# A change to a kernel

A Trainium2 kernel in raw Bass. Each change is traced through the code before it is run; then its result is given, and at the end why.

## The inputs

From the reference program:

~~~python
D_MODEL = 1024
BATCH = 1
SEQ = 256
DEPTH = 2
CHUNK = 64
N_MEM = 256
D_MIX = D_MODEL
D_GLA = D_MIX // 2
D_SGU = D_MIX - D_GLA
GLA_HEADS = 4
D_QK = D_GLA // 2
GLA_DK = D_QK // GLA_HEADS
GLA_DV = D_GLA // GLA_HEADS
GATE_RANK = 16
GATE_TEMP = 16.0
SGU_GROUPS = 4
SGU_BLOCK = 128
SGU_CH = D_SGU // SGU_GROUPS
XATTN_HEADS = 4
XATTN_DH = D_MODEL // XATTN_HEADS
N_EXPERTS = 16
N_EXPERT_GROUPS = 4
EXPERTS_PER_GROUP = N_EXPERTS // N_EXPERT_GROUPS
TOP_K = 2
D_EXPERT = D_MODEL // 2
DN_ALPHA = (2.0 * DEPTH) ** 0.25
DN_BETA = (8.0 * DEPTH) ** -0.25
LN_EPS = 1e-5
RMS_EPS = 1e-6
D_IN = 2 * D_QK + 2 * D_GLA + GATE_RANK + 2 * D_SGU
N_EVEN = (DEPTH + 1) // 2
N_ODD = DEPTH // 2
HEAD_DIM = 64
NEG = -1e30
BIG = 1e30
NORM_EPS = 1e-6
N_BUCKETS = 32
MAX_DISTANCE = 1024
N_BIAS_HEADS = 8
NSA_HEADS = 8
NSA_KV_HEADS = 2
NSA_GROUP = NSA_HEADS // NSA_KV_HEADS
CMP_LEN = 32
CMP_STRIDE = 16
CMP_HIDDEN = 256
SLC_BLOCK = 64
SLC_TOPN = 16
NSA_WINDOW = 512
NSA_QBLOCK = 128
def setup_inputs(seed=0):
    out = dict(first_inputs(seed))
    for name, value in second_inputs(seed + 1).items():
        if name != "x":
            out[name + "_2"] = value
    return out
def setup_inputs(seed=0):
    import zlib
    import numpy as np
    out = dict(_drawn_inputs(seed))
    spreads = {}
    factors = {'final_norm_2': 2.877,
     'norm_mix_2': 3.256,
     'nsa_pos_k_2': 8.0,
     'mla_q_norm_2': 6.135,
     'mla_kv_norm_2': 6.065,
     'swa_sinks_2': 8.0}
    for name, (base, spread) in spreads.items():
        noise = np.random.default_rng([zlib.crc32(name.encode()), seed]).standard_normal(out[name].shape)
        drawn = base * np.exp(spread * noise) if base else spread * noise
        out[name] = jnp.asarray(drawn.astype(out[name].dtype))
    for name, factor in factors.items():
        out[name] = (out[name] * factor).astype(out[name].dtype)
    return out
~~~

## The kernel

This version passes the check below. Parts that the changes do not touch are left out, as marked.

~~~python
from contextlib import ExitStack
import numpy as np
import concourse.bass as bass
from concourse import mybir
F32 = mybir.dt.float32
F32R = mybir.dt.float32r
I32 = mybir.dt.int32
ALU = mybir.AluOpType
ACT = mybir.ActivationFunctionType
AX = mybir.AxisListType
P = 128
S = 256
NT = S // P
D = 1024
DC = D // P
# ... lines 16 to 20 left out
GATE_RANK = 16
NEXP = 16
# ... lines 23 to 33 left out
HALF = PIECE // 2
HI_RING = 4
# ... lines 36 to 40 left out
DH = 64
PAIRS = 4
MLA_H = 4
MLA_SCALE = 192.0 ** -0.5
# ... lines 45 to 54 stand in the diff
NLIN_ODD = 4 + 2
NMOE = 3 * NEXP
# ... lines 57 to 69 stand in the diff
                halves += [2 * m, 2 * m + 1]
        base[tag] = len(halves)
        halves += range(2 * first, 2 * (first + NMOE))
    return halves, parts, base
# ... lines 74 to 93 left out
    at, out = 0, {}
# ... lines 95 to 102 left out
PARAM, PARAM_N = layout([
    ("w_alow", 2 * DC * 16), ("w_router", DC * 16), ("router_w_2", DC * 16),
# ... lines 105 to 107 left out
    ("router_b_2", 16), ("ada_b", 2 * ADA_COLS)])
NSA_WINDOW = 512
SWA_WINDOW = 128
def buckets(n):
    d = np.arange(n)
    bounds = [np.ceil(16 * 2.0 ** (3 * k / 8) - 1e-9) for k in range(16)]
    log_part = 15 + np.sum(d[:, None] >= np.array(bounds)[None, :], axis=1)
    return np.where(d < 16, d, np.minimum(log_part, 31))
def constants():
# ... lines 117 to 143 left out
    for k, window in enumerate((NSA_WINDOW, SWA_WINDOW)):
        of = buckets(window)
        for b in range(32):
            n = np.sum((of == b) & (np.arange(window) > t[:, :, None]), axis=2)
# ... lines 148 to 190 left out
        self.eng, self.sem, self.n = eng, sem, 0
# ... lines 192 to 198 left out
def program(nc, weights, ada, cst, prm, vecs, x_in, xT_in, memT_in, out, scratch):
    ctx = ExitStack()
    with ctx:
        def sb(name, *shape):
            return ctx.enter_context(nc.sbuf_tensor(name, [P, *shape], F32))
        def sem(name):
            return ctx.enter_context(nc.semaphore(name))
# ... lines 206 to 210 left out
        hi_plain, hi_ring = halves_view("hi_ring", HI_RING, HALF)
        x, x_as_parts = halves_view("x", NT, D)
        xT, xT_parts = halves_view("xT", DC, S)
        tokens_at = nc.sbuf_base - 4 * DC * S
        oT, oT_parts = halves_view("oT", DC, S)
        mix, mix_parts = halves_view("mix", NT, D)
        consts = sb("consts", CONST_N)
        params = sb("params", PARAM_N)
        work, work_parts = halves_view("work", 14336)
        third = (nc.sbuf_base - 4 * 14336 - tokens_at) // 4 + 2048
        tokens = nc.alloc_sbuf_tensor_at("tokens", [P, 2 * third], F32R, offset=tokens_at)
        mod_rows = sb("mod_rows", 2, D)
        small = sb("small", 560)
        psum = [ctx.enter_context(nc.psum_tensor(f"bank{b}", [P, 512], F32)) for b in range(NBANK)]
        silu_row = sb("silu_row", D)[:, :]
        def cut(t, at, *shape):
            n = int(np.prod(shape))
            ap = t[:, at:at + n]
            if len(shape) == 2:
                return ap.rearrange("p (a b) -> p a b", a=shape[0])
            if len(shape) == 3:
                return ap.rearrange("p (a b c) -> p a b c", a=shape[0], b=shape[1])
            return ap
        def cs(name, *shape):
            return cut(consts, CONST[name][0], *(shape or (CONST[name][1] - CONST[name][0],)))
        def pr(name, *shape):
            return cut(params, PARAM[name][0], *(shape or (PARAM[name][1] - PARAM[name][0],)))
# ... lines 238 to 242 left out
        xv = cut(work, 4096, NT, D)
        GL = 6144
        gqT = cut(work, GL, 2, S)
        gk = cut(work, GL + 512, NT, 256)
        gv = cut(work, GL + 1024, NT, 512)
        gr = cut(work, GL + 2048, NT, 512)
        su = cut(work, GL + 3072, NT, 512)
        sv = cut(work, GL + 4096, NT, 512)
        xqT = cut(work, GL, DC, S)
# ... lines 252 to 257 stand in the diff
        LNV = GL + 5120
        lnv = cut(work, LNV, 2, D)
        mixv = cut(work, LNV, 3, 512)
        EX = GL
# ... lines 262 to 274 left out
        pick, pick_parts = cut(mod_rows[:, 0, :], 0, NT, 2, P), cut(work_parts, 5248, NT, 2 * P)
# ... lines 276 to 279 left out
        src_hi = cut(work_parts, 0, NT, D)
# ... lines 281 to 283 left out
        aS = cut(mix[:, :, :].rearrange("p a b -> p (a b)"), 0, 2, 2, S)
        aP2 = cut(mix[:, :, :].rearrange("p a b -> p (a b)"), 1024, 2, 2, S)
        def aP(u):
# ... lines 287 to 289 left out
            if i == 3:
                return cut(work, 2048, 2, S) if u["name"][1] == "." else xT[:, 0:2, :]
# ... lines 292 to 307 left out
        gate_row = cut(work, MB, D)
        rowbuf = [cut(work, at, 4, UROW) for at in (2048, GL)]
# ... lines 310 to 331 left out
        slot = sm("slot", NT, TOTAL_COLS)
        slot_gate = sm("slot_gate", 3, PER_GROUP)
        control = ctx.enter_context(nc.sbuf_tensor("control", [P, 4 * 4], I32))
        gates = sm("gates", NT, 24)
# ... lines 336 to 346 stand in the diff
        pad_w = cut(work, GL + 3072, 2 * NT, 8, 33)
        R, _n = layout([("A", 32), ("B", 32), ("hi", 16), ("lo", 16), ("8a", 8), ("8b", 8), ("8c", 8), ("2a", 2),
                        ("g", 8), ("a", 8), ("b", 8), ("1", 8), ("2", 8), ("tmp", 32), ("q", 16), ("m", 4)])
        def ro(name, *shape):
# ... lines 351 to 375 left out
        ov_scattered, ov_done = sem("ov_scattered"), sem("ov_done")
# ... lines 377 to 382 left out
        xT_half, first_half = sem("xT_half"), sem("first_half")
        vecs_loaded = sem("vecs_loaded")
        vecs_used = sem("vecs_used")
        var_ready = sem("var_ready")
# ... lines 387 to 393 stand in the diff
        parts_hi, parts_lo = sem("parts_hi"), sem("parts_lo")
        turn_hi, att_hi = sem("turn_hi"), sem("att_hi")
        x_ready = sem("x_ready")
        gla_abs, gla_log, gla_g, gla_kd = sem("gla_abs"), sem("gla_log"), sem("gla_g"), sem("gla_kd")
# ... lines 398 to 412 left out
        def cross_units(tag):
            out = []
            for hp in range(2):
                for T in range(NT):
                    t = slice(T * P, (T + 1) * P)
                    out.append(dict(
                        name=f"{tag}.{hp}.{T}", nk=S, tiles=2, kp=P, bias=None, sink=None, gate=None,
# ... lines 420 to 423 left out
                        first=True, last=True, o=f"{tag}.o.{hp}.{T}", regions=4,
                        halves=[o_[:, 4 * hp:4 * hp + 4, t] for o_ in o_parts]))
            return out
        def pair_units(tag, q, branches, chunk0):
            out = []
            for i in range(PAIRS):
                for T in range(NT):
                    t = slice(T * P, (T + 1) * P)
                    for b, (kf, vf, n, g, biases, sink) in enumerate(branches):
                        nk_ = n or (T + 1) * P
                        tiles = 1 if n else T + 1
                        out.append(dict(
                            name=f"{tag}.{i}.{T}.{b}", nk=nk_, tiles=tiles, kp=min(nk_, P),
                            bias=biases(i, T), sink=sink and sink(i, T),
                            gate=None if g is None else g(i, T),
                            scores=[[(q[:, i, t], kf(i, a)[:, 0:nk_])] for a in range(2)],
                            pv=[(0, a, kt, vf(i, a, kt)) for a in range(2) for kt in range(tiles)],
                            first=b == 0, last=b == len(branches) - 1, o=f"{tag}.o.{i}.{T}",
# ... lines 442 to 468 left out
        def mla_units():
            out = []
            for i in range(2):
                for T in range(NT):
                    t = slice(T * P, (T + 1) * P)
                    n = (T + 1) * P
                    out.append(dict(
                        name=f"mla.{i}.{T}", nk=n, tiles=T + 1, kp=P, sink=None, gate=None,
# ... lines 477 to 481 left out
                        first=True, last=True, o=f"mla.o.{i}.{T}", regions=2,
# ... lines 483 to 500 left out
        def moe_jobs(tag):
# ... lines 502 to 510 left out
            for k in range(NEXP):
                last = k == NEXP - 1
# ... lines 513 to 572 left out
        def _(pe):
            taken = [0]
            release = [0]
            owed = [0]
            def piece():
                m = taken[0]
                taken[0] += 1
                n = 16 * (m // RING + 1)
                pe.wait_ge(slot_full[m % RING], n)
                release[0] += owed[0]
                owed[0] = 2
                return ring[:, m % RING, :]
            def split_piece(name):
                m, n = PARTS[name]
                assert m == taken[0], name
                taken[0] += 1
                pe.wait_ge(lo_ready, n + 2)
                release[0] += owed[0]
                owed[0] = 2
                parts = [Part(name, h) for h in range(2)]
                return [[side(p).rearrange("p (c n) -> p c n", c=DC // 2) for p in parts]
                        for side in (lambda p: p.hi, lambda p: p.lo)]
            def mm(o, lhsT, rhs, start, stop):
                ins = nc.tensor.matmul(o, lhsT, rhs, start=start, stop=stop)
                if release[0] and not stop:
                    ins.then_inc(halves_done, release[0])
# ... lines 599 to 609 left out
            def product(name, parts, fresh=None):
                bank = begin(name)
                for n, (c0, c1, rows, pairs) in enumerate(parts):
                    for k, (a, b) in enumerate(pairs):
                        if fresh and n == 0 and k % 6 == 0:
                            ready(f"{fresh}.{k // 6}")
                        ins = mm(bank[0:rows, c0:c1], a, b, k == 0, k == len(pairs) - 1)
                end(name, ins)
# ... lines 618 to 623 left out
            def columns(w, n=512):
                return w[:, 0:DC * n].rearrange("p (c n) -> p c n", c=DC)
            def natural(name, T, rhs, src=xT, n=512, at=0):
                product(name, [(at, at + n, P, [(src[:, c, T * P:(T + 1) * P], rhs(c)) for c in range(DC)])])
            def transposed(name, cols, src=xT):
                product(name, [(k * S, (k + 1) * S, f(0).shape[-1] if len(f(0).shape) == 2 else P,
                                [(f(c), src[:, c, :]) for c in range(DC)]) for k, f in enumerate(cols)])
            def moving(w, T, at, n, x_parts=x_parts):
                hi, lo = (lambda c, k=k: w[k][c // 4][:, c % 4, at:at + n] for k in range(2))
                t = slice(T * P, (T + 1) * P)
                return [pair for c in range(DC) for pair in ((x_parts[0][:, c, t], hi(c)), (x_parts[0][:, c, t], lo(c)),
                                                             (x_parts[1][:, c, t], hi(c)))]
            def still(w, m, x_parts=x_parts):
                hi, lo = (lambda c, k=k: w[k][c // 4][:, c % 4, m * P:(m + 1) * P] for k in range(2))
                return [pair for c in range(DC) for pair in ((hi(c), x_parts[0][:, c, :]), (lo(c), x_parts[0][:, c, :]),
                                                             (hi(c), x_parts[1][:, c, :]))]
# ... lines 640 to 687 left out
            def turn_rows(tag, src, n, free_now=False):
                names = [f"{tag}.{q}" for q in range(DC // 2)]
                into = [begin(name) for name in names]
                for T in range(NT):
                    pe.wait_ge(x_row, NT * n + T + 1)
                    for q, name in enumerate(names):
                        for j in range(2):
                            ins = nc.tensor.transpose(into[q][:, j * S + T * P:j * S + (T + 1) * P],
                                                      src[:, T, (2 * q + j) * P:(2 * q + j + 1) * P], ident)
                            if free_now and T == q == j == 0:
                                ins.then_inc(halves_done, owed[0])
# ... lines 699 to 733 left out
            def experts(tag):
# ... lines 735 to 764 left out
                def split(j, h):
                    part = Half(tag, j, h)
                    pe.wait_ge(lo_ready, part.n)
                    return part.hi, part.lo
# ... lines 769 to 790 left out
                def down(k, halves=(0, 1)):
# ... lines 792 to 795 left out
                    for h in halves:
                        hi, lo = (t.rearrange("p (c n) -> p c n", c=HC // 2) for t in split(PLACE_OF["d", k], h))
                        release[0] += 1
                        last = e == per - 1 and h == 1
# ... lines 800 to 813 left out
                def gate(k, half):
# ... lines 815 to 828 left out
                for k in range(NEXP):
                    last = k == NEXP - 1
# ... lines 831 to 927 left out
                pe.wait_ge(ov_done, layer + 1)
            def bias_rows():
                for h in range(8):
                    product(f"row.{h}", [(0, UROW, P, [(pr("rel_table")[0:33, h:h + 1].broadcast_to([33, P]),
                                                        cs("onehot")[0:33, :])])])
            def queries_and_keys(tg):
                w = columns(ring[:, 0, :])
                taken[0] += 1
                owed[0] = 2
                q_bank, k_bank = begin(f"{tg}.q"), begin(f"{tg}.k")
                def queries(m, rows):
                    for c in rows:
                        ins = mm(q_bank[:, m * S:(m + 1) * S], w[:, c, m * P:(m + 1) * P], xT[:, c, :], c == 0, c == DC - 1)
                    return ins
                def keys(T, rows):
                    for c in rows:
                        ins = mm(k_bank[:, T * S:(T + 1) * S], xT[:, c, T * P:(T + 1) * P], w[:, c, 256:512], c == 0, c == DC - 1)
# ... lines 945 to 952 left out
                end(f"{tg}.q", queries(1, range(DC)))
                keys(0, range(4, 8))
                ins = keys(1, range(DC))
# ... lines 956 to 976 stand in the diff
                        natural(f"{tg}.xv.{T}.{q}", T, lambda c: w[:, c, :], src=memT)
                def memory_keys(q):
                    w = columns(piece())
# ... lines 980 to 989 stand in the diff
                                    for T in range(NT)])
                projected("r")
                projected("sv")
                pe.wait_ge(gla_g, l + 1)
                product(f"{tg}.rem", [(T * 256, (T + 1) * 256, P, [(later, gg[:, T, :])]) for T in range(NT)])
                product(f"{tg}.dec", [(m * 4 + 2 * T, m * 4 + 2 * T + 2, P,
                                       [(gg[:, T, m * P:(m + 1) * P], inch16)])
                                      for m in range(2) for T in range(NT)])
                projected("u")
# ... lines 999 to 1001 left out
                for c in range(NCHUNK):
                    T = c // 2
                    product(f"{tg}.kv.{c}", [(m * 256, (m + 1) * 256, P,
# ... lines 1005 to 1008 left out
                ws = pr("w_s", 2, 4, P)
                for T in range(NT):
                    product(f"{tg}.mix.{T}", [(g * P, (g + 1) * P, P, [(ws[:, l, g, :], sv[:, T, g * P:(g + 1) * P])])
# ... lines 1012 to 1018 left out
                for c in range(NCHUNK):
                    T = c // 2
                    pe.wait_ge(gla_state, NCHUNK * l + c + 1)
                    product(f"{tg}.o.{c}", [(m * 256, (m + 1) * 256, P,
# ... lines 1023 to 1025 left out
                turn(f"{tg}.turn0", mix)
# ... lines 1027 to 1029 left out
                for q in range(2):
                    w = split_piece(f"{tg}.xq{q}")
                    for j in range(2):
                        product(f"{tg}.xq.{2 * q + j}", [(k * S, (k + 1) * S, P, still(w, 2 * j + k, q_parts)) for k in range(2)],
# ... lines 1034 to 1043 left out
                project_rows3(f"{tg}.xo", us)
# ... lines 1045 to 1049 left out
                if l == 0:
                    turn(f"{tg}.turn3", x, 3, 2)
            def route(name, weights):
                wr = pr(weights, DC, 16)
                product(name, [(T * 16, (T + 1) * 16, P, [(xT[:, c, T * P:(T + 1) * P], wr[:, c, :])
                                                         for c in range(DC)]) for T in range(NT)])
            def gate_rows(tag, cols):
                for q in range(2):
                    product(f"{tag}.{q}", [(j * P, (j + 1) * P, P,
# ... lines 1059 to 1062 left out
            def normed(tag, n):
                pe.wait_ge(x_ready, n)
                turn(tag, mix)
# ... lines 1066 to 1073 left out
            w = columns(piece())
            for j in range(2):
                transposed(f"e.q.{j}", [lambda c, i=i: w[:, c, i * P:(i + 1) * P] for i in (2 * j, 2 * j + 1)])
            w = split_piece("e.c")
# ... lines 1078 to 1081 left out
            w = split_piece("e.kw")
            transposed3("e.kw", w, (0,))
            both3("e.vw", w, 24)
            w = split_piece("e.mq")
# ... lines 1086 to 1088 left out
            for j, n in enumerate("kv"):
                w1 = piece().rearrange("p (c n) -> p c n", c=16)
                product(f"e.h1{n}", [(0, 256, 2 * N_CMP, [(flat[:, j, c, :], w1[:, c, :]) for c in range(16)])])
# ... lines 1092 to 1180 left out
        def _(act):
# ... lines 1182 to 1192 left out
            def whole(o, name, f=ACT.Identity, **kw):
                a, b = o.shape[1:] if len(o.shape) == 3 else (1, o.shape[1])
                n = a * b
                view = (lambda t: t[:, 0:n].rearrange("p (a b) -> p a b", a=a)) if len(o.shape) == 3 \
                    else (lambda t: t[0:o.shape[0], 0:n])
                carry(name, [(o, view)], f, **kw)
            def split(name):
                for h in range(2):
                    part = Part(name, h)
                    act.wait_ge(slot_full[part.slot], part.full)
                    if part.free:
                        act.wait_ge(halves_done, part.free)
                    fn(part.hi, part.raw, ACT.Identity).then_inc(hi_ready, 1)
            def turned(tag):
                for q in (0, 2):
                    whole(xT[:, 2 * q:2 * q + 2, :], f"{tag}.{q}")
            def turned_high(tag, hi):
                for q in range(DC // 2):
                    banks.wait_full(act, f"{tag}.{q}")
                    fn(hi[:, 2 * q:2 * q + 2, :], psum[banks.jobs[f"{tag}.{q}"][0]][:, :].rearrange("p (a b) -> p a b", a=2),
                       ACT.Identity).then_inc(turn_hi, 1)
            def x_hi(tag, q):
                banks.wait_drained(act, f"{tag}.{q}")
                fn(x_parts[0][:, 2 * q:2 * q + 2, :], xT[:, 2 * q:2 * q + 2, :], ACT.Identity).then_inc(parts_hi, 1)
# ... lines 1217 to 1278 left out
            def src_high(tag, T, ready_row):
                act.wait_ge(x_row, ready_row)
                fn(src_hi[:, T, :], (x if tag[0] in "01" else mix)[:, T, :], ACT.Identity).then_inc(src_split, 1)
            def scaled(tag):
                fn(mix[:, :, :], x[:, :, :], ACT.Identity, scale=ALPHA).then_inc(src_split, 1)
# ... lines 1284 to 1293 left out
            def experts(tag):
# ... lines 1295 to 1307 left out
                def split(what, k, halves=(0, 1)):
                    split_expert(tag, PLACE_OF[what, k], halves)
# ... lines 1310 to 1331 left out
                for k in range(NEXP):
                    last = k == NEXP - 1
# ... lines 1334 to 1339 left out
                    if not last:
                        split("g", k + 1)
                    tokens_place(k)
                    if not last and up_first(k + 1):
# ... lines 1344 to 1349 left out
                    else:
                        split("d", k)
                        hidden(k)
                        if not last:
# ... lines 1354 to 1373 left out
                    def split(what, e, parts=range(4)):
                        for q in parts:
                            i = 4 * POS[what, e] + q
                            w = Quarter(tag, i)
                            if w.free:
                                act.wait_ge(ov_used, w.free)
                            if i + HI_RING < QUARTERS:
                                load(i + HI_RING)
                            act.wait_ge(w.loaded, w.full)
                            fn(w.hi, w.raw, ACT.Identity).then_inc(ov_hi, 1)
# ... lines 1384 to 1419 left out
            act.dma_start(xT[:, 0:4, :], xT_in[:, 0:4, :]).then_inc(xT_half, 16)
            act.dma_start(xT[:, 4:8, :], xT_in[:, 4:8, :]).then_inc(xT_loaded, 16)
# ... lines 1422 to 1426 left out
            def bias_rows():
                for h in range(8):
                    whole(rowbuf[h // 4][:, h % 4, :], f"row.{h}")
# ... lines 1430 to 1437 left out
            act.wait_ge(c_loaded, 16)
            fn(silu_row, silu_row, ACT.Silu).then_inc(silu_c, 1)
            act.wait_ge(ones_set, 1)
# ... lines 1441 to 1462 stand in the diff
                        act.wait_ge(ada_summed, ADA_COLS * l + ADA_EARLY[l])
                        split(f"{tg}.out0")
                    if j == 1:
                        split(f"{tg}.out1")
                turned_high(f"{tg}.turn0", o_parts[0])
                split(f"{tg}.xq0")
                split(f"{tg}.xq1")
                def memory_values(q):
                    for T in range(NT):
                        whole(xv[:, T, q * 512:(q + 1) * 512], f"{tg}.xv.{T}.{q}")
                memory_values(0)
                turned_high(f"{tg}.turn1", q_parts[0])
                for j in range(4):
                    whole(xqT[:, 2 * j:2 * j + 2, :], f"{tg}.xq.{j}", scale=0.0625)
                    if j == 1:
                        split(f"{tg}.xo0")
                def second_values():
                    split(f"{tg}.xo1")
# ... lines 1481 to 1499 left out
            for j in range(2):
                whole(nq[:, 2 * j:2 * j + 2, :], f"e.q.{j}", scale=0.125)
# ... lines 1502 to 1518 left out
            for j in range(2):
                whole(mq[:, 2 * j:2 * j + 2, :], f"e.mq.{j}", scale=0.125)
            split("e.mk")
            for j, n in enumerate("kv"):
                whole(h1[0:2 * N_CMP, j, :], f"e.h1{n}", ACT.Gelu_apprx_tanh)
            for j, n in enumerate("kv"):
                whole(h1T[:, j, :, :], f"e.h1T{n}")
# ... lines 1526 to 1550 left out
            for T in range(NT):
                whole(cq[:, T, :], f"o.c.{T}")
            split("o.sk")
            for j in range(2):
                whole(swq[:, 2 * j:2 * j + 2, :], f"o.sq.{j}", scale=0.125)
            act.wait_ge(zeros_set, 3)
            carry("o.sk", [(swk[a * DH:(a + 1) * DH, a, :], lambda t, a=a: t[a * DH:(a + 1) * DH, 0:S]) for a in range(2)])
            carry("o.sv", [(swv[:, :, a, a * DH:(a + 1) * DH],
                            lambda t, a=a: t[:, :].rearrange("p (t c) -> p t c", t=2)[:, :, 128 + a * DH:128 + (a + 1) * DH])
                           for a in range(2)])
            for j in range(2):
                whole(qn[:, 2 * j:2 * j + 2, :], f"o.qn.{j}", scale=MLA_SCALE)
                whole(kn[:, 2 * j:2 * j + 2, :], f"o.kn.{j}")
            for T in range(NT):
                whole(lv[:, T, :], f"o.v.{T}")
            whole(qrT, "o.qrT")
# ... lines 1567 to 1573 left out
        def _(dve):
# ... lines 1575 to 1597 left out
            def split(name):
                for h in range(2):
                    part = Part(name, h)
                    dve.wait_ge(hi_ready, part.n)
                    tt(part.lo, part.raw, part.hi, ALU.subtract).then_inc(lo_ready, 1)
            def x_lo(first):
                for q in range(DC // 2):
                    dve.wait_ge(parts_hi, first + q + 1)
                    two = slice(2 * q, 2 * q + 2)
                    tt(x_parts[1][:, two, :], xT[:, two, :], x_parts[0][:, two, :], ALU.subtract).then_inc(parts_lo, 1)
            def turned(tag, dest=None):
                dest = xT if dest is None else dest
                for q in (1, 3):
                    p_ = bank(f"{tag}.{q}")
                    drained(f"{tag}.{q}", v.tensor_copy(dest[:, 2 * q:2 * q + 2, :],
                                                        p_[:, :].rearrange("p (a b) -> p a b", a=2)))
            turns = [0]
            def turned_low(tag, hi, lo):
                for q in range(DC // 2):
                    turns[0] += 1
                    dve.wait_ge(turn_hi, turns[0])
                    two = slice(2 * q, 2 * q + 2)
                    p_ = psum[banks.jobs[f"{tag}.{q}"][0]]
                    tt(lo[:, two, :], p_[:, :].rearrange("p (a b) -> p a b", a=2), hi[:, two, :], ALU.subtract) \
                        .then_inc(banks.drained[banks.jobs[f"{tag}.{q}"][0]], 1)
# ... lines 1623 to 1754 left out
            def route(tag, bname, first):
                p_ = bank(f"{tag}.logits")
                lg = p_[:, 0:32].rearrange("p (t e) -> p t e", t=2)
                if first:
                    drained(f"{tag}.logits", tt(rA, lg, pr("b_router").unsqueeze(1).broadcast_to([P, 2, 16]), ALU.add))
# ... lines 1760 to 1858 left out
            def experts(tag):
# ... lines 1860 to 1887 left out
                def split(what, k, halves=(0, 1)):
                    split_expert(tag, PLACE_OF[what, k], halves)
# ... lines 1890 to 1914 left out
                for k in range(NEXP):
                    last = k == NEXP - 1
# ... lines 1917 to 1940 left out
                with dve.If(over > 0):
# ... lines 1942 to 1982 left out
                    ins.then_inc(ov_done, 1)
                with dve.Else():
# ... lines 1985 to 1990 left out
                    dve.sem_inc(ov_done, 1)
                    last_set()
                dve.wait_ge(ov_done, layer + 1)
# ... lines 1994 to 1996 left out
            def modulation(l, loads):
                for _ in range(2 * loads):
                    k = adas[0] - ADA_COLS * l
                    adas[0] += 1
                    dve.wait_ge(ada_loaded[ada_slot(l, k)], ada_full(l, k))
                    here = ada_homes[ada_slot(l, k)]
                    v.tensor_tensor_reduce(out=here, in0=here, in1=silu_row, scale=1.0, scalar=0.0,
                                           op0=ALU.mult, op1=ALU.add,
                                           accum_out=sm("modc", 2, ADA_COLS)[:, l, k:k + 1]).then_inc(ada_summed, 1)
            def modulation_bias(l):
                assert adas[0] == ADA_COLS * (l + 1), adas[0]
                dve.wait_ge(ada_summed, ADA_COLS * (l + 1))
                cols = sm("modc", 2, ADA_COLS)[:, l, :]
                step(tt(cols, cols, pr("ada_b", 2, ADA_COLS)[:, l, :], ALU.add))
# ... lines 2011 to 2018 left out
            def adaptive_norm(tag, layer, gain, scale, shift):
                sum_squares(0, [x[:, T, :] for T in range(NT)], lambda T: mix[:, T, :])
                eps(slice(0, 2), stat_in[:, 0:2], 1.0 / D, RMS_EPS).then_inc(var_ready, 1)
                rstd(2)
                step(gained(layer, gain, scale))
                for T in range(NT):
                    step(v.tensor_scalar(mix[:, T, :], x[:, T, :], stat_out[:, T:T + 1], None, ALU.mult))
                tell_x()
                modulated(tag, layer, shift)
            def modulated(tag, layer, shift):
                for q in (1, 3):
                    p_ = bank(f"{tag}.{q}")
                    for j in range(2):
                        c = 2 * q + j
                        ins = v.tensor_scalar(xT[:, c, :], p_[:, j * S:(j + 1) * S], sm("modg")[:, c:c + 1],
# ... lines 2034 to 2041 left out
            def gated_rows(tag, turn):
                for T in range(NT):
                    for q in range(2):
                        p_ = bank(f"{tag}.{T}.{q}")
                        c = slice(q * 512, (q + 1) * 512)
                        drained(f"{tag}.{T}.{q}", tt(mix[:, T, c], p_[:, :], gate_row[:, c], ALU.mult))
                        step(tt(x[:, T, c], x[:, T, c], mix[:, T, c], ALU.add))
                    sum_squares(T, [x[:, T, :]], lambda k: mix[:, T, :])
                    eps(slice(T, T + 1), stat_in[:, T:T + 1], 1.0 / D, RMS_EPS).then_inc(var_ready, 1)
                    rstd(1)
                    for q in range(2):
                        c = slice(q * 512, (q + 1) * 512)
                        (step if q else step.later)(v.scalar_tensor_tensor(
                            out=mix[:, T, c], in0=x[:, T, c], scalar=stat_out[:, T:T + 1], in1=mod_rows[:, 0, c],
                            op0=ALU.mult, op1=ALU.mult))
                    tell_row(tt(mix[:, T, :], mix[:, T, :], mod_rows[:, 1, :], ALU.add))
                tell_x()
                turned(turn)
            def ffn_gain(layer):
                gained(layer, pr("norm_ffn", 2, 8)[:, layer, :], 32).then_inc(rows_wanted, 1)
            def gated_sum(tag):
                total = ysum(tag)
                step(tt(total, total, gate_row.unsqueeze(1).broadcast_to([P, NT, D]), ALU.mult))
                step(tt(x[:, :, :], x[:, :, :], total, ALU.add))
            step(v.memset(stat_in, 1.0))
            v.memset(alow[:, :], 1.0).then_inc(ones_set, 1)
            dve.wait_ge(setup_loaded, 32)
            pads, pad_max = sm("pads", 2 * NT, 8), sm("padmax", 2 * NT, 8)
            step(tt(pad_w, pr("rel_rows", 8, 33).unsqueeze(1).broadcast_to([P, 2 * NT, 8, 33]),
# ... lines 2071 to 2077 left out
            for l in range(DEPTH):
                v.memset(pr("w_s", 2, 4, P)[64:P, l, :, 0:64], 0.0).then_inc(ws_masked, 1)
            dve.wait_ge(mem_loaded, 32)
            dve.wait_ge(silu_c, 1)
# ... lines 2082 to 2091 stand in the diff
                ins = v.scalar_tensor_tensor(out=gE, in0=gg, scalar=-2.0, in1=z, op0=ALU.mult, op1=ALU.add)
                drained(f"{tg}.z", ins)
# ... lines 2094 to 2100 stand in the diff
                    ins = v.scalar_tensor_tensor(out=gkd[:, c, :], in0=gk[:, T, :], scalar=inch[:, c % 2:c % 2 + 1],
                                                 in1=gE[:, T, :], op0=ALU.mult, op1=ALU.mult)
                    if c < NCHUNK - 1:
                        step(ins)
                ins.then_inc(gla_kd, 1)
                banks.wait_drained(dve, f"{tg}.sv.1")
                bnb, mvb = sm("bnb", 8, 6), sm("mvb", 8, 2)
                for k in range(8):
                    T, g = divmod(k, 4)
                    step(v.bn_stats(bnb[:, k, :], sv[:, T, g * P:(g + 1) * P]))
# ... lines 2111 to 2113 left out
                for k in range(8):
                    T, g = divmod(k, 4)
                    part = sv[:, T, g * P:(g + 1) * P]
                    step(v.tensor_scalar(part, part, mvb[:, k, 0:1], stat_out[:, k:k + 1], ALU.subtract, ALU.mult))
                vectors_loaded()
                step(tt(sv, sv, mixv[:, 1:2, :].broadcast_to([P, NT, 512]), ALU.mult))
                tt(sv, sv, mixv[:, 2:3, :].broadcast_to([P, NT, 512]), ALU.add).then_inc(sgu_ready, 1)
# ... lines 2121 to 2139 left out
                for T in range(NT):
                    p_ = bank(f"{tg}.mix.{T}")
                    for g in range(SGU_GROUPS):
                        c = slice(g * P, (g + 1) * P)
                        ins = v.scalar_tensor_tensor(out=mix[:, T, 512 + g * P:512 + (g + 1) * P], in0=p_[:, c],
                                                     scalar=pr("b_s")[:, 4 * l + g:4 * l + g + 1],
# ... lines 2146 to 2148 left out
                    drained(f"{tg}.mix.{T}", ins)
                modulation(l, ADA_PLAN[l]["mixed"])
                split(f"{tg}.out0")
                for c in range(NCHUNK):
                    p_ = bank(f"{tg}.o.{c}")
                    rows = slice((c % 2) * 64, (c % 2) * 64 + 64)
                    drained(f"{tg}.o.{c}", v.tensor_copy(mix[rows, c // 2, 0:512], p_[rows, :]))
                sq = cut(oT[:, :, :].rearrange("p a b -> p (a b)"), 1024, NT, 512)
                o_ = mix[:, :, 0:512]
# ... lines 2158 to 2161 left out
                for T in range(NT):
                    oh = mix[:, T, 0:512].rearrange("p (h d) -> p h d", h=4)
# ... lines 2164 to 2168 left out
                turned_low(f"{tg}.turn0", *o_parts)
                split(f"{tg}.out1")
                residual(f"{tg}.out", l, ADA_PLAN[l]["out"], f"{tg}.xq0")
                layer_norm(x)
                tell_x()
                turned_low(f"{tg}.turn1", *q_parts)
                split(f"{tg}.xq1")
                modulation(l, ADA_PLAN[l]["query"] // 2)
                split(f"{tg}.xo0")
                modulation(l, ADA_PLAN[l]["query"] - ADA_PLAN[l]["query"] // 2)
                attention(numbered(cross_units(f"{tg}.x"), ATT[f"{tg}.x"]), lambda: split(f"{tg}.xo1"))
                residual_rows(f"{tg}.xo", l, ADA_PLAN[l]["xo"])
                turned(f"{tg}.turn2")
# ... lines 2182 to 2189 left out
                layer_norm(mix)
                if l == 0:
                    tell_x()
            adaptive_norm("e.turn0", 0, pr("norm_mix")[:, 0:8], 8, 0)
# ... lines 2194 to 2197 left out
            for j, pos in enumerate(("pos_k", "pos_v")):
                for a in range(2):
                    view = p_[a * DH:(a + 1) * DH, j * S:(j + 1) * S].rearrange("p (b r) -> p r b", r=16)
                    for odd in range(2):
                        for half in range(2):
                            ins = tt(flat[odd * DH:(odd + 1) * DH, j, 8 * half:8 * half + 8, a * N_CMP:(a + 1) * N_CMP],
                                     view[:, odd:16:2, half:half + N_CMP],
                                     pr(pos)[odd * DH:(odd + 1) * DH, 8 * half:8 * half + 8].unsqueeze(2)
# ... lines 2206 to 2229 left out
            adaptive_norm("o.turn0", 1, pr("norm_mix")[:, 8:16], 8, 0)
# ... lines 2231 to 2259 left out
            for j in range(2):
                ins = v.tensor_scalar(cT[:, j, :], p_[:, j * S:(j + 1) * S], pr("q_norm")[:, j:j + 1], None, ALU.mult)
# ... lines 2262 to 2265 left out
            drained("o.ckvT", v.tensor_scalar(cT[:, 2, :], p_[:, 0:S], pr("kv_norm")[:, 0:1], None, ALU.mult))
# ... lines 2267 to 2292 left out
            sum_squares(0, [x[:, T, :] for T in range(NT)], lambda T: mix[:, T, :])
            eps(slice(0, 2), stat_in[:, 0:2], 1.0 / D, RMS_EPS).then_inc(var_ready, 1)
            rstd(2)
            vectors_loaded()
            for T in range(NT):
                v.scalar_tensor_tensor(out=mix[:, T, :], in0=x[:, T, :], scalar=stat_out[:, T:T + 1],
                                       in1=silu_row, op0=ALU.mult, op1=ALU.mult).then_inc(out_ready, 1)
        @block.gpsimd
        def _(pool):
# ... lines 2302 to 2313 left out
            def rstd_rows():
                for T in range(NT):
                    rstd(1, T)
            step = Steps(pool, pool_steps)
# ... lines 2318 to 2324 stand in the diff
                        pool.wait_ge(mix_ready, l + 1)
                    elif k == ADA_EARLY[l] + 4:
                        banks.wait_drained(pool, f"{l}.turn0.3")
                    at = ada_slot(l, k)
                    pool.dma_start(ada_homes[at], ada[l, k:k + 1, :, :].rearrange("e p n -> p (e n)")) \
                        .then_inc(ada_loaded[at], 16)
# ... lines 2331 to 2333 left out
            for l in range(DEPTH):
# ... lines 2335 to 2338 left out
                first, second = ADA_EARLY[l] + 2, ADA_EARLY[l] + 2 * ADA_PLAN[l]["out"] + ADA_LATE
# ... lines 2340 to 2346 left out
                load_rows(l, range(second, ADA_COLS))
# ... lines 2348 to 2369 left out
        def _(sp):
# ... lines 2371 to 2390 left out
            for T in range(NT):
                sp.wait_ge(out_ready, T + 1)
                sp.dma_start(out[T * P:(T + 1) * P, :], mix[:, T, :]).then_inc(out_stored, 16)
# ... lines 2394 to 2399 left out
def layouts(a):
    weights = np.zeros((NPIECES, P, PIECE), np.float32)
    at = [0]
# ... lines 2403 to 2408 left out
    def put_cols(w):
        full = np.zeros((D, -(-w.shape[1] // 512) * 512), np.float32)
# ... lines 2411 to 2473 left out
    for name, key in (("pos_k", "nsa_pos_k_2"), ("pos_v", "nsa_pos_v_2")):
# ... lines 2475 to 2510 left out
~~~

## The check

Each version is built for the chip and then run in the instruction-level simulator with its race detector on. The run must end, and the outputs must be finite and agree with the reference within bounds. A version can fail by a data race, a semaphore race, a deadlock, NaN or inf, wrong values, a read of memory that it has not written, or a refusal by the build. The simulator fills memory that was never written with NaN and refuses most reads of bytes that still belong to an earlier tile.

## Change 1, to the kernel above

~~~diff
--- before.py
+++ after.py
@@ -45,10 +45,10 @@
 ADA_COLS = 6 * D // P
 ADA_EACH = 1
 ADA_LOADS = ADA_COLS // ADA_EACH
-ADA_FRONT = 8
+ADA_FRONT = [8, 5]
 ADA_LATE = 5
 ADA_PLAN = [{"key": 2, "gate": 4, "mixed": 2, "out": 4, "query": 8, "xo": 4},
-            {"key": 3, "gate": 7, "mixed": 1, "out": 4, "query": 5, "xo": 4}]
+            {"key": 3, "gate": 6, "mixed": 1, "out": 4, "query": 6, "xo": 4}]
 ADA_EARLY = [2 * (plan["key"] + plan["gate"] + plan["mixed"]) for plan in ADA_PLAN]
 NLIN1 = 5 + 2 + 2 + 2 + 2 + 2
 NLIN_EVEN = 8 + 2
@@ -57,13 +57,14 @@
 NPIECES = 2 * (NLIN1 + NMOE) + NLIN_EVEN + NMOE + NLIN_ODD + NMOE
 MOE_FIRST = {"0": NLIN1, "1": 2 * NLIN1 + NMOE, "e": 2 * NLIN1 + 2 * NMOE + NLIN_EVEN,
              "o": 2 * NLIN1 + 3 * NMOE + NLIN_EVEN + NLIN_ODD}
+SECOND_LAYER = "qk/ v/ r/ sv/ u/ xk0 xk1 out0/ out1/ xv0 xq0/ xq1/ xv1 xo0/ xo1/".split()
 FIRST_LAYER = "qk v r sv u xk0 xk1 out0/ out1/ xv0 xq0/ xq1/ xv1 xo0/ xo1/".split()
 EVEN_LAYER = "q c/ kw/ mq/ ck cv mk/ mv/ out0 out1".split()
 ODD_LAYER = "c sq/ sk/ up out0 out1".split()
 def split_halves():
     halves, parts, base = [], {}, {}
     for tag, first in MOE_FIRST.items():
-        linear = {"e": EVEN_LAYER, "o": ODD_LAYER}.get(tag, FIRST_LAYER)
+        linear = {"0": FIRST_LAYER, "1": SECOND_LAYER, "e": EVEN_LAYER, "o": ODD_LAYER}[tag]
         for m, name in enumerate(linear, first - len(linear)):
             if name.endswith("/"):
                 parts[f"{tag}.{name[:-1]}"] = (m, len(halves))
@@ -252,6 +253,8 @@
         gg = cut(oT[:, :, :].rearrange("p a b -> p (a b)"), 0, NT, 256)
         x_parts = [oT_parts[:, :, :], cut(mix_parts[:, :, :].rearrange("p a b -> p (a b)"), 0, DC, S)]
         o_parts, q_parts = [oT_parts[:, :, :], xT_parts[:, :, :]], [xT_parts[:, :, :], oT_parts[:, :, :]]
+        in_parts = [xT_parts[:, :, :], x_parts[1]]
+        in_lo = cut(mix[:, :, :].rearrange("p a b -> p (a b)"), 0, DC, S)
         gE = cut(oT[:, :, :].rearrange("p a b -> p (a b)"), 512, NT, 256)
         gkd = cut(oT[:, :, :].rearrange("p a b -> p (a b)"), 1024, NCHUNK, 256)
         states = cut(xT[:, :, :].rearrange("p a b -> p (a b)"), 0, NCHUNK, 2, 256)
@@ -336,11 +339,14 @@
         nm, den = sm("nm", 2, 2), sm("den", 2, 2)
         decay = sm("decay", 2, NCHUNK)
         alow = sb("alow", S)
-        ada_homes = [hi_plain[:, j // 2, j % 2 * D:(j % 2 + 1) * D] for j in range(ADA_FRONT)] + \
-            [mod_rows[:, 0, :], mod_rows[:, 1, :], cut(work, GL + 2048, D), cut(work, GL + 3584, D), mix[:, 0, :]]
+        ada_homes = [hi_plain[:, j // 2, j % 2 * D:(j % 2 + 1) * D] for j in range(ADA_FRONT[0])] + \
+            [mod_rows[:, 0, :], mod_rows[:, 1, :], cut(work, GL + 2048, D), cut(work, GL + 3584, D), mix[:, 0, :]] + \
+            [cut(work, at, D) for at in (2048, 3072, 4096, 5120, 13312)]
         def ada_slot(l, k):
             early = ADA_EARLY[l]
-            return k % ADA_FRONT if k < early else ADA_FRONT + (k - early) % ADA_LATE
+            if k < early:
+                return k % ADA_FRONT[l] + (0, ADA_FRONT[0] + ADA_LATE)[l]
+            return ADA_FRONT[0] + (k - early) % ADA_LATE
         def ada_full(l, k):
             of = [(a, j) for a in range(DEPTH) for j in range(ADA_COLS) if ada_slot(a, j) == ada_slot(l, k)]
             return 16 * (of.index((l, k)) + 1)
@@ -387,7 +393,7 @@
         rstd_ready = sem("rstd_ready")
         dve_steps, act_steps, pool_steps = sem("dve_steps"), sem("act_steps"), sem("pool_steps")
         att_max, att_exp, att_prob = sem("att_max"), sem("att_exp"), sem("att_prob")
-        ada_loaded = [sem(f"ada_loaded{j}") for j in range(ADA_FRONT + ADA_LATE)]
+        ada_loaded = [sem(f"ada_loaded{j}") for j in range(sum(ADA_FRONT) + ADA_LATE)]
         ada_summed = sem("ada_summed")
         c_loaded = sem("c_loaded")
         x_half, x_row = sem("x_half"), sem("x_row")
@@ -956,21 +962,31 @@
                 end(f"{tg}.k", ins)
             def first_layer(l):
                 tg = f"{l}"
+                def projected(n):
+                    if l == 0:
+                        w = columns(piece())
+                        for T in range(NT):
+                            natural(f"{tg}.{n}.{T}", T, lambda c: w[:, c, :])
+                    else:
+                        w = split_piece(f"{tg}.{n}")
+                        for T in range(NT):
+                            product(f"{tg}.{n}.{T}", [(0, 512, P, moving(w, T, 0, 512, in_parts))])
                 if l == 0:
                     queries_and_keys(tg)
                     pe.wait_ge(setup_loaded, 32)
+                wl = pr("w_alow", 2, DC * 16)[:, l, :].rearrange("p (c n) -> p c n", c=DC)
+                if l == 0:
+                    product(f"{tg}.alow", [(0, S, GATE_RANK, [(wl[:, c, :], xT[:, c, :]) for c in range(DC)])])
                 else:
                     for q in range(DC // 2):
                         ready(f"{l - 1}.turn3.{q}")
-                    w = columns(piece())
-                    transposed(f"{tg}.q", [lambda c, m=m: w[:, c, m * P:(m + 1) * P] for m in range(2)])
-                    product(f"{tg}.k", [(T * 256, (T + 1) * 256, P, [(xT[:, c, T * P:(T + 1) * P], w[:, c, 256:512])
-                                                                   for c in range(DC)]) for T in range(NT)])
-                wl = pr("w_alow", 2, DC * 16)[:, l, :].rearrange("p (c n) -> p c n", c=DC)
-                product(f"{tg}.alow", [(0, S, GATE_RANK, [(wl[:, c, :], xT[:, c, :]) for c in range(DC)])])
-                w = columns(piece())
-                for T in range(NT):
-                    natural(f"{tg}.v.{T}", T, lambda c: w[:, c, :])
+                    release[0] += owed[0]
+                    owed[0] = 0
+                    product(f"{tg}.alow", [(0, S, GATE_RANK, [(wl[:, c, :], t[:, c, :]) for c in range(DC) for t in (xT, in_lo)])])
+                    w = split_piece(f"{tg}.qk")
+                    product(f"{tg}.q", [(m * S, (m + 1) * S, P, still(w, m, in_parts)) for m in range(2)])
+                    product(f"{tg}.k", [(T * 256, (T + 1) * 256, P, moving(w, T, 256, 256, in_parts)) for T in range(NT)])
+                projected("v")
                 def memory_values(q):
                     w = columns(piece())
                     for T in range(NT):
@@ -980,10 +996,6 @@
                     for j in range(2):
                         transposed(f"{tg}.xk.{2 * q + j}",
                                    [lambda c, m=m: w[:, c, m * P:(m + 1) * P] for m in (2 * j, 2 * j + 1)], src=memT)
-                def projected(n):
-                    w = columns(piece())
-                    for T in range(NT):
-                        natural(f"{tg}.{n}.{T}", T, lambda c: w[:, c, :])
                 ready(f"{tg}.alow")
                 wa = pr("w_a2", 2, 256)[0:GATE_RANK + 1, l, :]
                 product(f"{tg}.z", [(T * 256, (T + 1) * 256, P, [(alow[0:GATE_RANK + 1, T * P:(T + 1) * P], wa)])
@@ -1441,22 +1453,35 @@
             for l in range(DEPTH):
                 tg = f"{l}"
                 if l:
-                    turned(f"{l - 1}.turn3")
+                    act.wait_ge(ov_done, 1)
+                    split(f"{tg}.qk")
+                    turned_high(f"{l - 1}.turn3", in_parts[0])
+                    split(f"{tg}.v")
+                    whole(alow[0:GATE_RANK, :], f"{tg}.alow")
                 whole(gqT, f"{tg}.q", scale=0.125)
-                whole(alow[0:GATE_RANK, :], f"{tg}.alow")
+                if l == 0:
+                    whole(alow[0:GATE_RANK, :], f"{tg}.alow")
+                else:
+                    split(f"{tg}.r")
                 for T in range(NT):
                     whole(gv[:, T, :], f"{tg}.v.{T}")
                 act.wait_ge(gla_abs, l + 1)
                 step(fn(gE, gE, ACT.Exp, scale=-1.0))
                 fn(gE, gE, ACT.Ln, bias=1.0).then_inc(gla_log, 1)
+                if l:
+                    split(f"{tg}.sv")
                 for T in range(NT):
                     whole(gr[:, T, :], f"{tg}.r.{T}", ACT.Silu)
+                if l:
+                    split(f"{tg}.u")
                 for T in range(NT):
                     whole(sv[:, T, :], f"{tg}.sv.{T}", ACT.Gelu_apprx_tanh)
                 whole(gE, f"{tg}.rem", ACT.Exp)
                 whole(decay, f"{tg}.dec", ACT.Exp)
                 for T in range(NT):
                     whole(su[:, T, :], f"{tg}.u.{T}", ACT.Gelu_apprx_tanh)
+                if l:
+                    act.wait_ge(ada_summed, ADA_COLS * l + ADA_EARLY[l] - 2 * ADA_PLAN[l]["mixed"])
                 for j in range(4):
                     whole(xkT[:, 2 * j:2 * j + 2, :], f"{tg}.xk.{j}")
                     if j == 0:
@@ -2082,10 +2107,16 @@
             for l in range(DEPTH):
                 tg = f"{l}"
                 if l:
-                    turned(f"{l - 1}.turn3")
+                    turned_low(f"{l - 1}.turn3", *in_parts)
+                    split(f"{tg}.qk")
+                    modulation(l, ADA_PLAN[l]["key"])
+                    split(f"{tg}.v")
                 p_ = bank(f"{tg}.k")
                 drained(f"{tg}.k", v.tensor_copy(gk, p_[:, :].rearrange("p (t n) -> p t n", t=2)))
-                modulation(l, ADA_PLAN[l]["key"])
+                if l:
+                    split(f"{tg}.r")
+                else:
+                    modulation(l, ADA_PLAN[l]["key"])
                 p_ = bank(f"{tg}.z")
                 z = p_[:, :].rearrange("p (t n) -> p t n", t=2)
                 step(v.tensor_scalar(gg, z, 0.0, None, ALU.min))
@@ -2094,7 +2125,13 @@
                 tell(gla_abs)
                 dve.wait_ge(gla_log, l + 1)
                 tt(gg, gg, gE, ALU.subtract).then_inc(gla_g, 1)
-                modulation(l, ADA_PLAN[l]["gate"])
+                if l:
+                    modulation(l, ADA_PLAN[l]["gate"] // 2)
+                    split(f"{tg}.sv")
+                    modulation(l, ADA_PLAN[l]["gate"] // 2)
+                    split(f"{tg}.u")
+                else:
+                    modulation(l, ADA_PLAN[l]["gate"])
                 banks.wait_drained(dve, f"{tg}.rem")
                 for c in range(NCHUNK):
                     T = c // 2
@@ -2318,7 +2355,7 @@
             def load_rows(l, rows):
                 for k in rows:
                     early = k < ADA_EARLY[l]
-                    last = k - (ADA_FRONT if early else ADA_LATE)
+                    last = k - (ADA_FRONT[l] if early else ADA_LATE)
                     if last >= (0 if early else ADA_EARLY[l]):
                         pool.wait_ge(ada_summed, ADA_COLS * l + last + 1)
                     elif k == ADA_EARLY[l] + 2:
~~~

### Trace

1. Hunks in order.
 - Constants: `ADA_FRONT = [8, 5]`. The layer 1 plan becomes key 3, gate 6, mixed 1, out 4, query 6, xo 4.
 - `SECOND_LAYER` marks qk, v, r, sv, u as split pieces, so the half numbering changes.
 - `in_parts` = F32R hi in xT plus F32R lo in mix. `in_lo` = F32 view of mix.
 - `ada_homes` gains work offsets 2048, 3072, 4096, 5120, 13312. `ada_slot` becomes per layer.
 - `ada_loaded` grows to `sum(ADA_FRONT) + ADA_LATE` semaphores.
 - PE: layer 1 runs alow first, then q, k, v in three-product form. The owed release moves onto alow.
 - PE: the old `projected` is removed from its later place.
 - ACT: waits `ov_done`, makes five splits, uses `turned_high`, drains alow before q, waits on `ada_summed` before xk.
 - DVE: `turned_low`, five splits, and modulation calls regrouped.
 - Pool: `last = k - (ADA_FRONT[l] ...)`.

2. Counts. Layer 1: 3+6+1+4+6+4 = 24, so 48 columns = `ADA_COLS`, and the assert in `modulation_bias` holds. `ADA_EARLY` = [2·8, 2·10] = [16, 20]. The odd-number risk `gate // 2` twice: 3+3 = 6, exact. Query 6//2 = 3, then 3.

3. Slots. Layer 0 early uses 0..7, late 8..12, layer 1 early 13..17. Homes: 8+5+5 = 18; semaphores: 13+5 = 18. The last home is 13312+1024 = 14336, exactly the end of `work`. Layer 1: k=0 goes to 13 (2048), k=4 to 17 (13312), k=5 back to 13 after `ada_summed` ≥ 48+1, k=19 to 17 after 48+15. `ada_full(1, 5)` is 32: each slot has one load in flight, since column k-5 was summed only after its own load. The Trainium skill warns about two DMAs in flight sharing one semaphore; that is excluded here.

4. Late rows. k=20, 21 use mod_rows. k=22 gives last = 17 < 20, so the `elif k == ADA_EARLY[l] + 2` branch waits `mix_ready`; k=24 waits turn0.3 drained before writing mix row 0. The bound `second` = 20+8+5 = 33: k=32 needs 28 sums, which are 20+8 after `out`. Row 47 needs 43 sums; before xo there are 20+8+12 = 40, the same number as the old 22+8+10. No new Pool cycle appears from these counts.

5. Half numbering. `SECOND_LAYER` has 5+2+2+6 = 15 names = `NLIN1`, so qk begins at piece 15+48 = 63 and the PE order qk, v, r, sv, u, xk0, xk1 agrees with `assert m == taken[0]`. The old ada homes in `hi_plain` would now collide with these splits; layer 1 early rows have left them, so that collision is gone.

6. Can `split("1.qk")` on ACT deadlock, as PE releases its owed half only after `ready("0.turn3.q")`, which needs ACT's `turned_high`? Let qk occupy positions n, n+1. With `HI_RING = 4` they reuse n-4, n-3, the piece before the last expert piece. `down` does `release[0] += 1` per half, so those are signalled by matmuls on the halves after them. The last halves, n-2 and the owed n-1, are needed by `split("1.v")`, which stands after `turned_high`. By then DVE can finish `turned_low`, PE passes `ready`, and the first alow matmul carries the release (k=0, not stop). The body of `Part.free` is left out; with the ring depth as named, no cycle.

7. The rest of the chain:
 - ACT split r needs qk released, by the first v.0 matmul. That needs lo v, which DVE makes after 6 modulation columns.
 - DVE split v precedes the drain of k, but v.0 needs only its own bank; k's bank being full does not block it.
 - ACT split sv needs v released, by the first r matmul; lo r is made by DVE before z. PE's z follows `ready` of alow, drained early by ACT.
 - ACT split u needs r released, by the first sv matmul; lo sv comes after 3 gate modulations. lo u comes after the other 3, before DVE waits on rem.
 ACT and DVE split in the same order qk, v, r, sv, u, so `hi_ready` and `lo_ready` counts match.

8. The ACT wait before xk: 48+20-2 = 66. DVE has done 6+6+6 = 18 columns before it waits on rem, so 66 is reached. After 66, columns 18 and 19 remain, in homes 5120 and 13312. The definition of `xkT` is left out; if it holds 2048..4095, it is clear. `xv` at 4096..6143 is written after ACT's wait for 48+20 = 68. `mixv` ends at 12800 and lnv at 13312, so neither meets the fifth home.

9. turn3. ACT writes four hi pairs, each inc `turn_hi`. DVE counts `turns[0]` in the same turn order, subtracts hi from the bank, then increments drained. PE's `ready` therefore covers hi and lo. ACT does not increment drained here, so each job has one increment.

10. Is mix free as the lo buffer? `layer_norm(mix)` precedes `tell_x`, and turn3 transposes x. DVE's `turned_low` waits through ACT for PE's turn3, so its reads of mix are over. Readers of in_lo end with u. The next printed write to mix is after bank `mix.T`, which PE issues after u; the Trainium skill says matmuls complete in program order. The hi half in xT is overwritten by `states` only after the kv products, also after u. gg, gE and gkd sit in oT, which in_parts avoids.

11. Operands and values. alow multiplies F32 wl by xT and by in_lo, 16 terms into one group: w·(hi+lo). `still` and `moving` use F32R on both sides; half = 4×512, `c // 4` picks the half, m=0,1 gives columns 0..255 for q, `at=256, n=256` gives k. Each output stays within one 2 KiB bank, and groups sharing it run one after another, so the second group's clearing of bits meets a finished sum.

12. Bank assignment. The order alow, q, k differs from the old q, k, alow. The body of `begin` is left out. PE's block is traced first and ACT and DVE look up `banks.jobs` by name, so printed lines show no order dependence.

13. When may Pool start filling work 2048..6143 and 13312? The wait at the top of `for l in range(DEPTH)` is left out. The old homes were in the hi ring, so some wait on the end of the experts was already needed there. Whether it also covers the last expert-output readers in `work` cannot be seen. On ACT the new `act.wait_ge(ov_done, 1)` covers the overflow path's use of the hi ring. If the Pool wait is on `halves_done`, the alow release after turn3 would cover both and precede DVE's `modulation`.

14. Weighing. No certain fault emerges. The riskiest new access is Pool's first loads into `work` while layer 0's tail ends; its closing line is left out, so a data race there is the leading alternative, with a deadlock over `halves_done` second. The later reuse of 2048..4095 is closed by the new wait for 66, and lo in mix by PE order through u. The forecast is a pass.

Verdict before the run: it passes the check (chance of passing: 73 in 100).

### Result

The version read memory that it had not written, or went out of bounds.

~~~text
RuntimeError: Attempt to read data for sbuf tensor xT (id: 12) accessed memory that's potentially conflicting with
  - xT_parts_52 (line 210, 
~~~

## Trying a fix

The message refuses a read through tensor `xT`, id 12, because its bytes conflict with `xT_parts_52`; it is cut after line 210. In layer 1, `turned_high(..., in_parts[0])` writes those bytes through `xT_parts`. The added alow product is the printed reader: it takes `t[:, c, :]` for `t in (xT, in_lo)`, so it reads the F32 view of bytes that the F32R view wrote. `in_lo` repeats the slip over `mix`, whose bytes `turned_low` writes through `mix_parts`. This repair gives alow F32 bytes and q, k, v, r, sv and u F32R bytes, each read through its writing view. The oT bytes are needed by `gg`, `gE` and `gkd`. So `turned` fills `xT` for alow, the high part goes to mix, and after alow the low part replaces `xT` through `xT_parts`.

~~~diff
--- before.py
+++ after.py
@@ -254,6 +254,5 @@
         x_parts = [oT_parts[:, :, :], cut(mix_parts[:, :, :].rearrange("p a b -> p (a b)"), 0, DC, S)]
         o_parts, q_parts = [oT_parts[:, :, :], xT_parts[:, :, :]], [xT_parts[:, :, :], oT_parts[:, :, :]]
-        in_parts = [xT_parts[:, :, :], x_parts[1]]
-        in_lo = cut(mix[:, :, :].rearrange("p a b -> p (a b)"), 0, DC, S)
+        in_parts = [x_parts[1], xT_parts[:, :, :]]
         gE = cut(oT[:, :, :].rearrange("p a b -> p (a b)"), 512, NT, 256)
         gkd = cut(oT[:, :, :].rearrange("p a b -> p (a b)"), 1024, NCHUNK, 256)
@@ -399,4 +398,5 @@
         x_half, x_row = sem("x_half"), sem("x_row")
         parts_hi, parts_lo = sem("parts_hi"), sem("parts_lo")
+        in_split = sem("in_split")
         turn_hi, att_hi = sem("turn_hi"), sem("att_hi")
         x_ready = sem("x_ready")
@@ -983,6 +983,7 @@
                     release[0] += owed[0]
                     owed[0] = 0
-                    product(f"{tg}.alow", [(0, S, GATE_RANK, [(wl[:, c, :], t[:, c, :]) for c in range(DC) for t in (xT, in_lo)])])
+                    product(f"{tg}.alow", [(0, S, GATE_RANK, [(wl[:, c, :], xT[:, c, :]) for c in range(DC)])])
                     w = split_piece(f"{tg}.qk")
+                    pe.wait_ge(in_split, DC)
                     product(f"{tg}.q", [(m * S, (m + 1) * S, P, still(w, m, in_parts)) for m in range(2)])
                     product(f"{tg}.k", [(T * 256, (T + 1) * 256, P, moving(w, T, 256, 256, in_parts)) for T in range(NT)])
@@ -1456,5 +1457,9 @@
                     act.wait_ge(ov_done, 1)
                     split(f"{tg}.qk")
-                    turned_high(f"{l - 1}.turn3", in_parts[0])
+                    turned(f"{l - 1}.turn3")
+                    for q in range(DC // 2):
+                        banks.wait_drained(act, f"{l - 1}.turn3.{q}")
+                        two = slice(2 * q, 2 * q + 2)
+                        fn(in_parts[0][:, two, :], xT[:, two, :], ACT.Identity).then_inc(in_split, 1)
                     split(f"{tg}.v")
                     whole(alow[0:GATE_RANK, :], f"{tg}.alow")
@@ -2108,6 +2113,11 @@
                 tg = f"{l}"
                 if l:
-                    turned_low(f"{l - 1}.turn3", *in_parts)
+                    turned(f"{l - 1}.turn3")
                     split(f"{tg}.qk")
+                    dve.wait_ge(in_split, DC // 2)
+                    banks.wait_drained(dve, f"{tg}.alow")
+                    for q in range(DC // 2):
+                        two = slice(2 * q, 2 * q + 2)
+                        tt(in_parts[1][:, two, :], xT[:, two, :], in_parts[0][:, two, :], ALU.subtract).then_inc(in_split, 1)
                     modulation(l, ADA_PLAN[l]["key"])
                     split(f"{tg}.v")
~~~

Each reader now uses the view that wrote its bytes. ACT adds 4 to `in_split`, DVE waits for those and for alow to be drained, then adds 4, and PE waits for 8 before q. Alow needs neither part, so the waits form no cycle in the printed lines. New risks are the in-place subtraction over two views, ACT writing `mix` where DVE did before, and one more semaphore. The first `ada` loads into `work` may hide another race. Chance of passing: 66 in 100.

The patched version passed the check.

The patched version passes the check; it was not run on a chip. Each layer 1 read of this input now uses the view that wrote it. The run did not test the `xT` and `in_lo` reads apart. The patch adds order that change 1 did not have: the low parts replace the bytes that alow reads, so they, and with them q and k, wait until alow is drained. Against change 1, ACT and DVE each run 2 more instructions on this input, 6 in place of 4. The split form of all five projections stays.

## Why change 1 failed

The rule is that this simulator refuses most reads of bytes through a tensor other than the one that holds them; it comes from the check's description and the message. `ready(f"{l - 1}.turn3.{q}")` orders the accesses in time but does not change the holder. A chip would see the same bytes after the same waits: checker only. Before the change, `turned(f"{l - 1}.turn3")` wrote `xT` itself, and every layer 1 product on that input read `xT`.

The trace in hindsight. Step 11 is where it went wrong. It accepted "alow multiplies F32 wl by xT and by in_lo" on dtype and arithmetic, assuming that overlapping tensors may be read under either name. Step 1 had already noted `in_parts` as F32R and `in_lo` as an F32 view of mix, and step 9 had followed the hi and lo writes. Setting those writes beside `for t in (xT, in_lo)`, with the stated refusal, shows the failure before any run.

Step 10 also speaks of "Readers of in_lo" ending with u. `in_lo` is read only by alow; the readers through u use `in_parts[1]`. The lifetime conclusion stands for those bytes.

Step 14 named Pool's first loads into `work` and a `halves_done` deadlock as the leading alternatives. The patched version keeps those loads and the release on alow, and its run shows neither. The counts recomputed in steps 2 to 5 hold: 48 columns, 18 slots, the 49 and 63 sum waits, and piece 63.

To carry over. When a change moves a producer to another tensor handle over the same SBUF bytes, compare the handle of each new read with that of the last write; a semaphore and equal addresses do not satisfy this simulator. Read through the writer's handle, or let the bytes be written through the reader's handle until that reader is done.
